# A change to a kernel

A Trainium2 kernel in raw Bass. Each change is traced through the code before it is run; then its result is given, and at the end why.

## The inputs

From the reference program:

~~~python
D_MODEL = 1024
BATCH = 1
SEQ = 128
DEPTH = 2
DEC_BATCH = 1
DEC_SEQ = 256
PAST_LEN = 128
GRID_W = 64
MOD_CHUNKS = 6
EPS = 1e-6
POOL_WIDTH = D_MODEL // 2
POOL_GROUPS = 4
POOL_GROUP_W = POOL_WIDTH // POOL_GROUPS
POOL_WINDOWS = (2, 4, 8, 16)
N_Q_HEADS = 8
N_KV_HEADS = 2
GQA_GROUP = N_Q_HEADS // N_KV_HEADS
HEAD_DIM = 64
ATTN_WIDTH = N_Q_HEADS * HEAD_DIM
KV_WIDTH = N_KV_HEADS * HEAD_DIM
WINDOW = 128
BLOCK = 128
ROPE_BASE = 10000.0
ATTN_SCALE = HEAD_DIM ** -0.5
SSD_HEADS = 16
SSD_HEADDIM = 64
SSD_INNER = SSD_HEADS * SSD_HEADDIM
SSD_GROUPS = 2
HEADS_PER_GROUP = SSD_HEADS // SSD_GROUPS
D_STATE = 128
CONV_W = 5
CHUNK = 128
CONV_CH = SSD_INNER + 2 * SSD_GROUPS * D_STATE
N_BRANCH = 3
D_FF = 4 * D_MODEL
IN_SIZES = (POOL_WIDTH, ATTN_WIDTH, KV_WIDTH, KV_WIDTH, SSD_INNER, CONV_CH, 2 * SSD_HEADS, N_BRANCH * D_MODEL)
IN_COLS = sum(IN_SIZES)
kernel_name = "hybrid_pool_swa_ssd_prefix_dit_step"
~~~

The reference program's inputs, by name, type and shape:

~~~text
x_prompt: float32 [1, 128, 1024]
x_sample: float32 [1, 256, 1024]
cache_k: float32 [1, 2, 128, 2, 64]
cache_v: float32 [1, 2, 128, 2, 64]
state_ssd: float32 [1, 2, 2, 16, 64, 128]
c: float32 [1, 1024]
c_ctx: float32 [1024]
w_mod: float32 [2, 1024, 6144]
b_mod: float32 [2, 6144]
norm1_g: float32 [2, 1024]
norm2_g: float32 [2, 1024]
w_in: float32 [2, 1024, 6944]
pool_w: float32 [2, 4, 128, 128]
pool_scale: float32 [2, 512]
w_pool_o: float32 [2, 512, 1024]
q_norm_g: float32 [2, 64]
k_norm_g: float32 [2, 64]
attn_sink: float32 [2, 8]
w_attn_o: float32 [2, 512, 1024]
conv_w: float32 [2, 5, 1536]
conv_b: float32 [2, 1536]
dt_bias: float32 [2, 2, 16]
a_log: float32 [2, 2, 16]
d_skip: float32 [2, 16]
ssd_norm_g: float32 [2, 1024]
w_ssd_o: float32 [2, 1024, 1024]
w_out: float32 [2, 1024, 1024]
w_mlp1: float32 [2, 1024, 4096]
w_mlp2: float32 [2, 4096, 1024]
~~~

## The kernel

This version passes the check below. Parts that the changes do not touch are left out, as marked.

~~~python
from contextlib import ExitStack
import numpy as np
import concourse.bass as bass
from concourse import mybir
F32 = mybir.dt.float32
F32R = mybir.dt.float32r
ALU = mybir.AluOpType
ACT = mybir.ActivationFunctionType
AX_X = mybir.AxisListType.X
P = 128
D = 1024
KT = D // P
DEPTH = 2
CTX = 128
LAT = 256
T = CTX + LAT
TT = T // P
EPS = 1e-6
HD = 64
NQ, NKV = 8, 2
NQK = NQ + NKV
# ... lines 22 to 25 left out
SH = 16
HG = 8
# ... lines 28 to 37 left out
CVW = CTX + 2 + LAT
PPW = 8 + CTX + 8 + LAT + 8
SEG = ((0, CTX), (CTX, T))
STEPS_OF = {"mod1": 1, "mod2": 1, "kvd": 3, "q": 3, "z": 3}
# ... lines 42 to 47 stand in the diff
LATE_AFTER = {6 + 4 * e: e for e in range(LATE)}
# ... lines 49 to 78 left out
        fill = [u for name, n in POOL_FILL + SSD_FILL for u in run(l, name, n)]
# ... lines 80 to 88 left out
ORDER = unit_order()
UNIT = {u: n for n, u in enumerate(ORDER)}
# ... lines 91 to 95 left out
RAW = 8
# ... lines 97 to 99 left out
for _n, (_l, _name, _i) in enumerate(ORDER):
    STEP_ENDS.append((STEP_ENDS[-1] if _n else 0) + STEPS_OF.get(_name, 2))
    _loads[_n % RAW] += 32 if _name == "kvd" else 16
    LOADS.append(_loads[_n % RAW])
# ... lines 104 to 109 stand in the diff
    def claim(tile, among=(0, 1, 2, 3)):
# ... lines 111 to 114 left out
        used[b] = tile
# ... lines 116 to 138 left out
        fill = [(name, i) for name, n in POOL_FILL for i in range(n)]
# ... lines 140 to 143 left out
GATES = {"gpa": 0, "gpb": 1, "gaa": 2, "gab": 3, "gsa": 4, "gsb": 5}
GATED = {"poa": 0, "pob": 1, "aoa": 2, "aob": 3, "so": 4}
# ... lines 146 to 152 stand in the diff
CONST_FIRST = CONST["upper"][0]
def constants():
    out = np.zeros((P, CONST_COLS), np.float32)
    r = np.arange(P)
    def put(name, value):
        a, b = CONST[name]
        out[:value.shape[0], a:b] = value.reshape(value.shape[0], -1)
# ... lines 160 to 167 left out
    rope = np.zeros((P, 2, 2, HD), np.float32)
    for t in range(2):
        pos = t * P + r
        for half, at in enumerate((pos // GRID_W, pos % GRID_W)):
# ... lines 172 to 176 left out
    edge = np.zeros((P, 4, 2, 8), np.float32)
    for g, w in enumerate(WINDOWS):
        for i in range(8):
            edge[:, g, 0, i] = w / (min(i + w // 2, CTX) - max(i - w // 2, 0))
            at = CTX - 8 + i
            edge[:, g, 1, i] = w / (min(at + w // 2, CTX) - max(at - w // 2, 0))
    put("edge", edge)
# ... lines 184 to 192 stand in the diff
                  norm2_g, w_in, pool_w, pool_scale, w_pool_o, q_norm_g, k_norm_g, attn_sink, w_attn_o, conv_w,
# ... lines 194 to 215 left out
    with ExitStack() as ctx:
        def sb(name, shape, dt=F32):
            return ctx.enter_context(nc.sbuf_tensor(name, shape, dt))
        def sb_two_types(name, name_r, shape):
            offset = (nc.sbuf_base + 31) // 32 * 32
            return sb(name, shape), nc.alloc_sbuf_tensor_at(name_r, shape, F32R, offset=offset)
        def sem(name):
            return ctx.enter_context(nc.semaphore(name))
        slots = [sb_two_types(f"raw{i}", f"wlo{i}", [P, 1024]) for i in range(RAW)]
        raw, wlo = [r[:] for r, _ in slots], [w[:] for _, w in slots]
        whi = sb("whi", [P, WS, 1024], F32R)
        xT = sb("xT", [P, KT, T])
        def rows_of(name):
# ... lines 229 to 235 stand in the diff
        blo += [lo[:] for _, lo in gate2_blo]
        arena_g = sb("arena_g", [P, 4 * T + KT * T])
        arena_s = sb("arena_s", [P, 7680])
# ... lines 239 to 247 left out
        tb = sb("tb", [P, 4, 392])
        rows_a = sb("rows_a", [100, P])
        rows_b = sb("rows_b", [48, P])
# ... lines 251 to 258 left out
        dts = sb("dts", [P, 14, TT * 2 * SH])
        small = sb("small", [P, 112])
        bank = [ctx.enter_context(nc.psum_tensor(f"bank{i}", [P, 512], F32)) for i in range(4)]
        seg_ps = ctx.enter_context(nc.psum_tensor("seg_ps", [P, 2, 512], F32))
        y_ps = ctx.enter_context(nc.psum_tensor("y_ps", [P, 2, 512], F32))
        aux = y_ps[:, 1, :]
        ybank = y_ps[:, 0, :]
        def const(name):
            a, b = CONST[name]
            return cst[:, a:b]
        ident, upper, lower, ones = const("ident"), const("upper"), const("lower"), const("ones")
# ... lines 270 to 277 stand in the diff
        crow = arena_s[0:16, 0:P]
        modrows = {(0, 1): arena_s[:, 3072:3584]}
        for at in ((0, 0), (1, 0), (1, 1)):
# ... lines 281 to 288 left out
        hot = const("hot")
# ... lines 290 to 295 left out
        ew = arena_s[:, 0:2048].rearrange("p (b h i) -> p b h i", b=2, h=HG)
# ... lines 297 to 307 left out
        cpad = arena_s[:, 6544:6544 + 2 * CPW].rearrange("p (j t) -> p j t", j=2)
# ... lines 309 to 321 stand in the diff
            return (pcol[:, 0:60].rearrange("p (w j) -> p w j", w=CONV_W), pcol[:, 60:72], pcol[:, 72:80], pcol[:, 80:88],
                    pcol[:, 88:92], pcol[:, 92:100], pcol[:, 100:148])
# ... lines 324 to 329 stand in the diff
        yhalf = small[:, 100:106]
# ... lines 331 to 334 left out
        raw_loaded = [sem(f"raw_loaded{i}") for i in range(RAW)]
        hi_ready, lo_ready, gemm_step = sem("hi_ready"), sem("lo_ready"), sem("gemm_step")
# ... lines 337 to 347 left out
        qkv_ready, qksq_ready, qkn_ready, qkrot_ready = (sem("qkv_ready"), sem("qksq_ready"), sem("qkn_ready"),
                                                         sem("qkrot_ready"))
        qkT_done, qkT_ready = sem("qkT_done"), sem("qkT_ready")
        scores_ready, nbias_ready, probs_exp, sexp_ready, probs_ready = (sem("scores_ready"), sem("nbias_ready"),
                                                            sem("probs_exp"), sem("sexp_ready"), sem("probs_ready"))
# ... lines 353 to 355 left out
        cpad_ready, conv_ready, silu_ready, xtm_done, xtm_ready = (sem("cpad_ready"), sem("conv_ready"),
# ... lines 357 to 373 stand in the diff
        gate_ready, gated_ready, merged_step, merged_full, m_hi, m_ready = (sem("gate_ready"), sem("gated_ready"),
# ... lines 375 to 391 left out
        def step_end(l, name, i, m=None):
            u = UNIT[l, name, i]
            return STEP_ENDS[u] if m is None else STEP_ENDS[u] - STEPS_OF.get(name, 2) + m + 1
# ... lines 395 to 425 left out
        def tm_cols(i):
            return slice(i * P, (i + 1) * P)
        CV = ((0, P), (CTX + 2, CTX + 2 + P), (CTX + 2 + P, CVW))
        @block.sync
        def _(sp):
            sp.dma_start(xbuf[:, 0, :], x_prompt.rearrange("b s d -> (b s) d")).then_inc(x_loaded, 16)
            sp.dma_start(xbuf[:, 1:3, :], x_sample.rearrange("b (t s) d -> s (b t) d", s=P)).then_inc(x_loaded, 16)
            sp.dma_start(cst[:, 0:CONST_FIRST], consts[:, 0:CONST_FIRST]).then_inc(const_loaded, 16)
            sp.dma_start(crow[0:8, :], c_ctx.rearrange("(r p) -> r p", p=P)).then_inc(cond_loaded, 16)
            sp.dma_start(crow[8:16, :], c.rearrange("b (r p) -> (b r) p", p=P)).then_inc(cond_loaded, 16)
            def issue(l, name, i, src, width):
                u = UNIT[l, name, i]
                nk = src.shape[0] // P
                if u >= RAW:
# ... lines 440 to 445 stand in the diff
                issue(l, name, i, w[k0:k0 + 512, c0:c0 + 256], 256)
            def mod(l, name, i):
                wide(l, name, i, w_mod_r, l * D + (i % 4) * 256, (i // 4 + (4 if name == "mod2" else 0)) * 512)
            def columns_in(l):
                if l:
                    sp.wait_ge(pcol_ready, l)
# ... lines 452 to 476 left out
            for l in range(DEPTH):
# ... lines 478 to 528 left out
                def store_states(g):
                    for e in range(2):
                        sp.wait_ge(state_staged, (l * 2 + g) * 2 + e + 1)
# ... lines 532 to 536 left out
                for r, (load, name, i) in enumerate(rounds):
                    load(name, i)
                    if r == 0:
# ... lines 540 to 545 stand in the diff
                        (gate_unit if name in GATES else out_unit)(name, i)
                        first_mod2("fill", fills.index((name, i)))
                    if name == "gaa":
                        sp.wait_ge(pmix_done, l * 4 + 4)
                        sp.wait_ge(conv_ready, l * 12 + 12)
                        load_states(0)
                    if name == "aob":
                        store_states(0)
                        sp.wait_ge(state_out, (l * 2 + 1) * 32)
# ... lines 555 to 608 left out
        def _(pe):
# ... lines 610 to 623 left out
            for l in range(DEPTH):
# ... lines 625 to 760 left out
                def x_transposes(j):
                    pe.wait_ge(silu_ready, l * 12 + j + 1)
                    if j == 0:
                        pe.wait_ge(qkv_ready, l * 6 + 6)
                    if j >= 2:
                        pe.wait_ge(xtm_ready, l * 10 + j - 1)
                    src = tb[:, 2 + j % 2, 0:CVW] if j < 8 else bc_cm[:, j - 8, :]
# ... lines 768 to 776 stand in the diff
                        if n >= 2:
# ... lines 778 to 780 left out
                        for i in range(4):
                            src = qk[:, n, tm_cols(i)] if n < TT else kdup[:, i, tm_cols(n - TT)]
                            ins = nc.tensor.transpose(qkT_at[n][:, tm_cols(i)], src, ident)
                        ins.then_inc(qkT_done, 1)
# ... lines 785 to 790 stand in the diff
                    if name == "xbc":
                        qk_transposes({7: (0, 1), 9: (2, 3), 10: (4,)}.get(i, ()))
                def scores(i):
                    t, hp = PAIRS[i]
                    a, b = (384, 512) if t == 0 else (0, 384)
                    if i >= 1:
                        pe.wait_ge(probs_exp, l * 24 + 2 * i)
                    for h in range(2):
                        part = slice(64 * h, 64 * h + 64)
                        ins = nc.tensor.matmul(seg_ps[:, h, 0:b - a], qT[part, hp, tm_cols(t)], kT[part, hp // 2, a:b],
                                               start=True, stop=t == 0)
                    if t:
                        at = P if t == 1 else 0
# ... lines 804 to 835 left out
                def fill(n=1, between=None):
                    for _ in range(n):
                        name, i = fillers[filled[0]]
                        filled[0] += 1
                        if name in GATES:
                            gemm_cm(name, i, ahi, alo, 4 * (i % 2), i % 2 == 0, i % 2 == 1, between=between)
                            continue
                        if name == "poa" and i == 0:
                            pe.wait_ge(pmix_ready, l * 4 + 4)
                        if name == "aoa" and i == 0:
                            pe.wait_ge(attn_ready, l * 12 + 12)
                        gemm_cm(name, i, bhi, blo, 4 if name[0] == "a" else 0, True, True, between=between)
# ... lines 848 to 858 left out
                for i in range(12):
                    fill(between=lambda: half_way(i))
# ... lines 861 to 894 stand in the diff
                        pe.wait_ge(attn_ready, l * 12 + 12)
                    if t or g:
                        pe.wait_ge(y_free, (l * 2 + g) * 3 + t)
                    for h in range(HG):
                        ins = nc.tensor.matmul(ybank[:, h * 64:h * 64 + 64], ew[:, (g + t) % 2, h, :],
                                               xbuf[:, t, (g * HG + h) * 64:(g * HG + h) * 64 + 64], start=h == 0, stop=h == 7,
                                               skip_group_check=True)
                    ins.then_inc(ydiag_done, 1)
                for g in range(2):
                    def state_sum(n, t):
                        single(g, n)
                        pe.wait_ge(dtxd_ready, (l * 2 + g) * 4 + n - 2)
                        nc.tensor.matmul(aux, b_tm[:, t, tm_cols(g)], dtxd[:, n - 3, :], start=True, stop=True).then_inc(aux_done, 1)
# ... lines 908 to 919 left out
                    def yoff(n, t, e, s):
                        single(g, n)
                        a, b = CV[t]
                        nc.tensor.matmul(aux, bc_cm[:, 2 + g, a:b], st[:, s, :], start=True, stop=True).then_inc(aux_done, 1)
                    def inner_products():
                        single(g, 0)
                        for t, (a, b) in enumerate(CV):
                            ins = nc.tensor.matmul(aux[:, tm_cols(t)], bc_cm[:, g, a:b], bc_cm[:, 2 + g, a:b], start=True, stop=True,
                                                   skip_group_check=True)
                        ins.then_inc(aux_done, 1)
                    slot = SSD_SLOTS[g]
                    if g:
# ... lines 932 to 958 stand in the diff
                    fill(slot[5])
                    fill(slot[8])
# ... lines 961 to 974 left out
                        mod_columns(0, 1)
# ... lines 976 to 982 stand in the diff
# ... lines 983 to 1042 left out
        def _(act):
# ... lines 1044 to 1058 left out
            for l in range(DEPTH):
# ... lines 1060 to 1062 left out
                def done(name, i, m=None, of=l):
                    act.wait_ge(gemm_step, step_end(of, name, i, m))
# ... lines 1065 to 1164 left out
                def first_tap(b):
                    for j in (2 * b, 2 * b + 1):
# ... lines 1167 to 1171 left out
                        nc.scalar.activation(tb[:, 2 + j % 2, 0:CVW], cpad[:, j % 2, 0:CVW], ACT.Identity, bias=convb[:, j:j + 1],
                                             scale=convw[:, 0, j:j + 1]).then_inc(tap_ready, 1)
# ... lines 1174 to 1178 left out
                def x_copies(b):
                    for j in (2 * b, 2 * b + 1):
# ... lines 1181 to 1183 left out
                        nc.scalar.copy(dst, src).then_inc(xtm_ready, 1)
                def pool_in(b):
                    ahead("pool", 2 * b + 1)
                    for m in range(2):
# ... lines 1188 to 1191 left out
                        nc.scalar.copy(pu[:, g, 16 + CTX:16 + T], src[:, CTX:T]).then_inc(pu_ready, 1)
                def kdup_rows():
                    act.wait_ge(qkrot_ready, l + 1)
                    act.wait_ge(param_loaded, (l + 1) * 9 * 16)
                    for n, src in enumerate((qk[:, 1, 512:640], qk[:, 2, 512:640], kvc[:, 0, :], qk[:, 0, 512:640])):
# ... lines 1197 to 1202 stand in the diff
                        if n < TT:
                            dst, src = qT[:, :, tm_cols(n)], qkT_at[n].rearrange("p (h t) -> p h t", h=4)
                        else:
                            dst, src = kT[:, n - TT, :], qkT_at[n]
                        nc.scalar.copy(dst, src).then_inc(qkT_ready, 1)
                if l == 0:
                    act.wait_ge(rest_loaded, 16)
                    for n, name in enumerate(("ident", "mask1", "mask2")):
                        nc.scalar.copy(mask_r[:, n, :], const(name)).then_inc(tri_ready, 1)
# ... lines 1212 to 1214 left out
                nc.scalar.activation(rsq, ssq, ACT.Sqrt, bias=eps, scale=1.0 / HD).then_inc(qkroot_ready, 1)
                for b in range(6):
# ... lines 1217 to 1222 stand in the diff
                        pool_in(0)
# ... lines 1224 to 1247 left out
                def gate_rows(name, i):
                    for m in range(2):
                        tile = i - 1 + m
                        at = GATES[name] * 4 + tile
# ... lines 1252 to 1265 left out
                def fill(n=1, between=None):
                    for _ in range(n):
                        name, i = filler[filled[0]]
                        filled[0] += 1
                        ahead(name, i)
                        if between:
                            between()
                        if name in GATES and i % 2 == 1:
                            gate_rows(name, i)
                fill()
                prob_exp(0)
                for i in range(12):
# ... lines 1278 to 1280 left out
                    nc.scalar.copy(probT[:, :, 0:n * P], y_ps[:, :, 0:n * P]).then_inc(pT_ready, 1)
                    if i < 11:
# ... lines 1283 to 1309 stand in the diff
                    act.wait_ge(aux_done, (l * 2 + g) * 11 + n + 1)
                    nc.scalar.copy(dst, aux).then_inc(signal, 1)
                    return signal
                for g in range(2):
                    def keep(n, dst, signal, value):
                        evac(g, n, dst, signal)
                        act.wait_ge(signal, value)
# ... lines 1317 to 1336 stand in the diff
                        i = 3 * n + t
# ... lines 1338 to 1417 left out
        def _(dve):
# ... lines 1419 to 1431 left out
            def link(ins):
                linked[0] += 1
                ins.then_inc(dve_link, 1)
                dve.wait_ge(dve_link, linked[0])
# ... lines 1436 to 1445 left out
            for l in range(DEPTH):
# ... lines 1447 to 1450 left out
                def done(name, i, m=None):
                    dve.wait_ge(gemm_step, step_end(l, name, i, m))
# ... lines 1453 to 1598 left out
                def qk_rope():
                    qkh = qk.rearrange("p t (h d) -> p t h d", d=HD)
                    rt = rtmp.rearrange("p t (h d) -> p t h d", d=HD)
                    for t in (1, 2):
# ... lines 1603 to 1606 left out
                        for j in range(2):
                            half = s[:, :, j, :].unsqueeze(1).to_broadcast([P, NQK, 2, 16])
# ... lines 1609 to 1615 left out
                def softplus():
                    dve.wait_ge(kvd_ready, (l + 1) * TT)
                    by_t = lambda v: v.rearrange("p (t h) -> p t h", t=TT)
                    wide = lambda v: v.unsqueeze(1).to_broadcast([P, TT, 2 * SH])
                    nc.vector.tensor_tensor(by_t(dtv), by_t(dtr), wide(dtb), ALU.add).then_inc(dt_step, 1)
                    dve.wait_ge(dt_step, l * 4 + 1)
                    nc.vector.scalar_tensor_tensor(dta, dtv, -1.0, dtv, ALU.mult, ALU.max).then_inc(dt_step, 1)
                    dve.wait_ge(dt_act, l * 4 + 1)
                    nc.vector.tensor_scalar(dtw, dte, 1.0, None, ALU.add).then_inc(dt_step, 1)
# ... lines 1625 to 1627 left out
                    link(nc.vector.reciprocal(dtd, dtd))
                    dve.wait_ge(dt_act, l * 4 + 3)
                    link(nc.vector.tensor_tensor(dtl, dtl, dtd, ALU.mult))
# ... lines 1631 to 1645 stand in the diff
                qk_norm()
# ... lines 1647 to 1692 left out
                def fill(n=1, between=None):
                    for _ in range(n):
                        name, i = filler[filled[0]]
                        filled[0] += 1
                        ahead(name, i)
                        if between and name not in GATED:
                            between()
                        if name not in GATED:
                            continue
                        half, attn = name[2] == "b", name[0] == "a"
                        for m in range(2):
                            k = 4 * half + 2 * i + m
                            at = 8 * attn + k
                            done(name, i, m)
                            gated(k, at, (l, name, 2 * i + m), mtmp if attn else merged[:, k, :], gate[k % 4] if attn else merged[:, k, :])
                            if attn:
                                dve.wait_ge(gated_ready, l * 24 + at + 1)
                                link(nc.vector.tensor_tensor(merged[:, k, :], merged[:, k, :], mtmp, ALU.add))
                            if m == 0 and between:
                                between()
# ... lines 1713 to 1722 left out
                for i in range(12):
# ... lines 1724 to 1732 left out
                    if i == 1 or i == 3:
# ... lines 1734 to 1758 stand in the diff
                def skip_columns(g):
                    diag = tb[:, 3, 0:T].rearrange("p (t n) -> p t n", t=TT)
                    link(nc.vector.tensor_tensor(diag, cbs[:], ident.unsqueeze(1).to_broadcast([P, TT, P]), ALU.mult))
                    link(nc.vector.tensor_reduce(cb_diag[:], diag, AX_X, ALU.add))
                    back = dta.rearrange("p (t e h) -> p t e h", t=TT, e=2)[:, :, 1, g * 8:g * 8 + 8]
                    link(nc.vector.tensor_tensor(skips[:, g], back, cb_diag[:].unsqueeze(2).to_broadcast([P, TT, HG]), ALU.mult))
# ... lines 1765 to 1771 stand in the diff
                def next_state(g, n, t, e, src, dst):
# ... lines 1773 to 1775 left out
                    nc.vector.tensor_tensor(st[:, dst, :], st[:, dst, :], aux, ALU.add).then_inc(aux_free, 1)
                def y_diag(g, t):
                    cols = slice(g * 512, g * 512 + 512)
                    dve.wait_ge(xd_ready, (l * 2 + g) * 3 + t + 1)
                    dve.wait_ge(ydiag_done, (l * 2 + g) * 3 + t + 1)
                    dve.wait_ge(dtxd_ready, (l * 2 + g) * 4 + (4, 2, 1)[t])
                    nc.vector.tensor_tensor(xbuf[:, t, cols], dtx[:, (g + t) % 2, :], ybank, ALU.add).then_inc(y_free, 1)
                    dve.wait_ge(y_free, (l * 2 + g) * 3 + t + 1)
# ... lines 1784 to 1789 left out
                for g in range(2):
                    def take_products():
# ... lines 1792 to 1794 left out
                        nc.vector.tensor_copy(cbs[:], aux[:, 0:T].rearrange("p (t n) -> p t n", t=TT)).then_inc(aux_free, 1)
                        dve.wait_ge(aux_free, (l * 2 + g) * 11 + 1)
                    slot = SSD_SLOTS[g]
# ... lines 1798 to 1804 left out
                    fill(slot[1])
                    weigh(g, 0)
# ... lines 1807 to 1814 stand in the diff
                    y_diag(g, 1)
# ... lines 1816 to 1938 left out
        def _(pool):
            pool_links = [0]
            def link(ins):
                pool_links[0] += 1
                ins.then_inc(pool_link, 1)
                pool.wait_ge(pool_link, pool_links[0])
# ... lines 1945 to 1957 left out
            for l in range(DEPTH):
                for g in range(4):
# ... lines 1960 to 1971 left out
                    for a, b in ((8, 8 + CTX), (16 + CTX, 16 + T)):
# ... lines 1973 to 1986 stand in the diff
                                                   xbuf[:, t, g * 512:g * 512 + 512].rearrange("p (h d) -> p h d", d=HD),
                                                   values.unsqueeze(2).to_broadcast([P, HG, HD]), ALU.mult)
                def skip_rows(g, t):
# ... lines 1990 to 1992 left out
                    if n >= 2:
                        pool.wait_ge(y_free, l * 6 + n - 1)
                    weighted(dtx[:, n % 2, :], skips[:, g, t, :], g, t).then_inc(xd_ready, 1)
                for g in range(2):
# ... lines 1997 to 2016 stand in the diff
                if l + 1 < DEPTH:
# ... lines 2018 to 2037 left out
~~~

## The check

Each version is built for the chip and then run in the instruction-level simulator with its race detector on. The run must end, and the outputs must be finite and agree with the reference within bounds. A version can fail by a data race, a semaphore race, a deadlock, NaN or inf, wrong values, a read of memory that it has not written, or a refusal by the build. The simulator fills memory that was never written with NaN and refuses most reads of bytes that still belong to an earlier tile. The race detector takes semaphore waits and drains, with what follows from them, as order. Queue order serves between TensorE's matmuls and transposes, except in the row-tile case below; on another engine it does not order a compute instruction's write after an earlier compute instruction's read, whatever the distance. It also counts as data races, when nothing orders them, two engines on one PSUM bank and 32-partition quadrant, reads included; two matmuls from different row tiles of one tiling mode into one bank and quadrant; and two Pool instructions in which different Q7 cores both read or both write the same 16 partitions, the cores being counted from each operand's start partition. A wait on an engine's compute instruction covers its earlier compute instructions. Most reads of SBUF or PSUM bytes last written under another tensor's name are refused, padding included.

## Change 1, to the kernel above

~~~diff
--- before.py
+++ after.py
@@ -42,6 +42,9 @@
 POOL_FILL = (("gpa", 4), ("gpb", 4), ("poa", 2), ("pob", 2))
 SSD_FILL = (("gaa", 4), ("aoa", 2), ("gab", 4), ("aob", 2), ("gsa", 4), ("gsb", 2))
 SSD_SLOTS = ((1, 1, 1, 1, 1, 1, 1, 1, 1), (1, 1, 1, 1, 1, 1, 1, 1, 0))
+FILLS = [(name, i) for name, n in POOL_FILL + SSD_FILL for i in range(n)]
+ROWS_AFTER = (11, 14, 16, 18, 23, 25)
+SUMS_AFTER = ("xbc", 4)
 MOD_GAP = 4
 MOD_START = 4
 LATE = 12
@@ -104,6 +107,7 @@
     if _name[0:3] != "mod":
         SPLIT.append(_n)
 SPLIT_AT = {u: n for n, u in enumerate(SPLIT)}
+ROWS_AT = {UNIT[(l,) + FILLS[f]] + RAW: (l, n) for l in range(DEPTH) for n, f in enumerate(ROWS_AFTER)}
 def tile_banks():
     banks, used = {}, {0: None, 1: None, 2: None, 3: None}
     lru = [0, 1, 2, 3]
@@ -146,7 +150,7 @@
 CONST = {}
 _c = 0
 for _name, _n in (("ident", P), ("ones", P), ("comb", 16), ("eps", 1), ("upper", P), ("lower", P), ("mask1", P), ("mask2", P),
-                  ("rope", 2 * 2 * HD), ("edge", 4 * 16), ("slot", 10), ("hot", 63), ("after", P)):
+                  ("rope", 2 * 2 * HD), ("edge", 4 * 16), ("hot", 63), ("after", P)):
     CONST[_name] = (_c, _c + _n)
     _c += _n
 CONST_COLS = _c
@@ -184,9 +188,6 @@
     put("after", (r[:, None] > r[None, :]).astype(np.float32))
     put("eps", np.full((P, 1), EPS, np.float32))
     put("hot", np.tile(np.eye(1, 63, 31, dtype=np.float32), (P, 1)))
-    kinds = np.zeros((6, 8), np.float32)
-    kinds[:, 0:4] = ((1, -1, -1, 1), (0, 1, 0, -1), (0, 0, 1, 1), (1, 1, 0, 0), (1, 1, 0, 0), (0, 0, 1, 1))
-    put("slot", np.concatenate([kinds[:, r % 32 // 4].T, (r[:, None] % 4 == np.arange(4)[None, :]).astype(np.float32)], 1))
     put("comb", np.tile(np.kron(np.eye(8), [[1, 0], [0, 1], [1, 0], [0, 1]]), (4, 1)).astype(np.float32))
     return out
 def backbone_step(nc, consts, x_prompt, x_sample, cache_k, cache_v, state_ssd, c, c_ctx, w_mod, b_mod, norm1_g,
@@ -229,7 +230,8 @@
             t = sb(name, [P, KT, T + 2], F32R)
             return t, [t[:, k, 0:T] for k in range(KT)]
         (ahi_all, ahi), (alo_all, alo) = rows_of("ahi"), rows_of("alo")
-        bhi_all, blo_low = sb("bhi", [P, KT, T], F32R), sb("blo", [P, 4, T], F32R)
+        ahead_rows, bhi_all = sb_two_types("ahead_rows", "bhi", [P, KT, T])
+        back_rows, blo_low = sb_two_types("back_rows", "blo", [P, 4, T])
         bhi, blo = [bhi_all[:, k, :] for k in range(KT)], [blo_low[:, k, :] for k in range(4)]
         gate2_blo = [sb_two_types(f"gate2_{k}", f"blo{k}", [P, T]) for k in range(4, 8)]
         gate2 = [g[:] for g, _ in gate2_blo]
@@ -270,8 +272,6 @@
         rope = const("rope").rearrange("p (t s d) -> p t s d", t=2, s=2)
         edge = const("edge").rearrange("p (g e i) -> p g e i", g=4, e=2)
         comb, eps = const("comb"), const("eps")
-        hi_part, full_part, keep_row, unit_row, keep_col, unit_col = (const("slot")[:, i:i + 1] for i in range(6))
-        own_head = const("slot")[:, 6:10]
         backward = const("after").bitcast(mybir.dt.int32)
         tri = (upper, lower)
         qkT_at = (ybank, aux, ybank, aux, ybank)
@@ -309,13 +309,9 @@
         mtmp = tb[:, 2, 0:T]
         rstd2 = arena_s[:, 0:T]
         sq_sum = arena_g[:, 0:T]
-        acs_hi = bhi_all[:, 2:4, :].rearrange("p k t -> p (k t)")
-        acs_col = bhi_all[:, 2:4, :].rearrange("p k t -> p (k t)").rearrange("p (i n) -> p i n", n=P)
-        acs_row = bhi_all[:, 0:2, :].rearrange("p k t -> p (k t)")
-        adt_slots = tb[:].rearrange("p a b -> p (a b)")[:, 0:6 * P]
-        acs_part = tb[:].rearrange("p a b -> p (a b)")[:, 0:6 * P]
-        log_slots = tb[:].rearrange("p a b -> p (a b)")[:, 6 * P:12 * P]
-        spread = blo_low[:].rearrange("p k t -> p (k t)")[:, 0:8 * P].rearrange("p (b h i) -> p b h i", b=2, h=4)
+        to_rows = (ahead_rows[:].rearrange("p k t -> p (k t)")[:, 0:HG * P],
+                   back_rows[:].rearrange("p k t -> p (k t)")[:, 0:HG * P])
+        acs_dram = nc.dram_tensor("acs_rows", (DEPTH, 2, TT * SH, P), F32).ap()
         ytmp = tb[:].rearrange("p a b -> p (a b)")[:, 0:512]
         def columns(l):
             pcol = pcols[:, l, :]
@@ -324,6 +320,13 @@
         qg, kg, sink = bcast[:, 0:64], bcast[:, 64:128], bcast[:, 128:136]
         dtb, alog, dskip = bcast[:, 136:168], bcast[:, 168:200], bcast[:, 200:216]
         (dtr, dtv, dta, dte, dtw, dtl, dtm, dtd, dtf, adt, acs, eac, etot, wdec) = [dts[:, i] for i in range(14)]
+        acs_total, total, lead = dts[:, 10:12].rearrange("p i n -> p (i n)"), eac, dtv
+        def by_dir(v, e):
+            return v.rearrange("p (e t h) -> p e t h", e=2, t=TT)[:, e]
+        def by_tile(v, e):
+            return v.rearrange("p (t e h) -> p t e h", t=TT, e=2)[:, :, e, :]
+        def head_at(t, e, g):
+            return e * TT * SH + t * SH + g * HG
         nsink, nmax, nbias, sadd, sexp = (small[:, 0:8], small[:, 8:10], small[:, 10:12], small[:, 12:14],
                                           small[:, 14:16])
         den, rden, ysum, yrs = small[:, 16:18], small[:, 18:20], small[:, 20:23], small[:, 24:27]
@@ -357,17 +360,17 @@
                                                    sem("silu_ready"), sem("xtm_done"), sem("xtm_ready"))
         pu_ready, pooled_ready, pmix_done, pmix_hi, pmix_ready = (sem("pu_ready"), sem("pooled_ready"),
                                                    sem("pmix_done"), sem("pmix_hi"), sem("pmix_ready"))
-        acsT_done, acsT_ready, rows_ready, spread_ready = (sem("acsT_done"), sem("acsT_ready"), sem("rows_ready"),
-                                                           sem("spread_ready"))
+        rows_ready, rows_stored, lead_ready, total_used = (sem("rows_ready"), sem("rows_stored"), sem("lead_ready"),
+                                                           sem("total_used"))
+        to_loaded = [sem(f"to_loaded{e}") for e in range(2)]
         dt_step, dt_act, adt_ready, cum_done, acs_ready, rem_ready, decay_ready, wdec_ready = (
             sem("dt_step"), sem("dt_act"), sem("adt_ready"), sem("cum_done"), sem("acs_ready"), sem("rem_ready"),
             sem("decay_ready"), sem("wdec_ready"))
         aux_done, aux_free = sem("aux_done"), sem("aux_free")
         skip_ready, dtxd_ready, xd_ready = sem("skip_ready"), sem("dtxd_ready"), sem("xd_ready")
         st_ready = sem("st_ready")
-        seg_taken = sem("seg_taken")
-        seg_done, exp_ready, w_ready, ydiag_done, y_free = (sem("seg_done"), sem("exp_ready"), sem("w_ready"),
-                                                            sem("ydiag_done"), sem("y_free"))
+        ahead_sum, back_sum, picked, exp_ready = sem("ahead_sum"), sem("back_sum"), sem("picked"), sem("exp_ready")
+        w_ready, ydiag_done, y_free = sem("w_ready"), sem("ydiag_done"), sem("y_free")
         state_loaded, state_staged, state_out = sem("state_loaded"), sem("state_staged"), sem("state_out")
         zs_ready, yz_ready, ysq_ready, yn_ready, ytrans, ssd_hi, ssd_ready = (sem("zs_ready"), sem("yz_ready"),
                           sem("ysq_ready"), sem("yn_ready"), sem("ytrans"), sem("ssd_hi"), sem("ssd_ready"))
@@ -440,6 +443,19 @@
                     sp.wait_ge(gemm_step, STEP_ENDS[u - RAW])
                 sp.dma_start(raw[u % RAW].rearrange("p (k n) -> p k n", k=1024 // width)[:, 0:nk, 0:src.shape[1]],
                              src.rearrange("(k p) n -> p k n", p=P)).then_inc(raw_loaded[u % RAW], 16)
+                if u in ROWS_AT:
+                    load_rows(*ROWS_AT[u])
+            def load_rows(l, n):
+                g, t = n // TT, n % TT
+                if n == 0:
+                    sp.wait_ge(rows_stored, (l + 1) * 32)
+                    sp.wait_ge(gemm_step, step_end(l, "pob", 1))
+                for e, used in enumerate((ahead_sum, picked)):
+                    if n:
+                        sp.wait_ge(used, l * 6 + n)
+                    src = acs_dram[l, e, t * SH + g * HG:t * SH + g * HG + HG, :]
+                    sp.dma_start(to_rows[e], src.rearrange("(o h) i -> o (h i)", o=1).to_broadcast([P, HG * P]))\
+                        .then_inc(to_loaded[e], 16)
             def wide(l, name, i, w, k0, c0):
                 issue(l, name, i, w[k0:k0 + 256, c0:c0 + 512], 512)
             def tall(l, name, i, w, k0, c0):
@@ -540,6 +556,9 @@
                         sp.wait_ge(qkn_ready, l + 1)
                         sp.dma_start(new_k_r[l * P:l * P + P, :], qk[:, 0, 512:640]).then_inc(kv_out, 16)
                         sp.dma_start(new_v_r[l * P:l * P + P, :], val[:, 0, :]).then_inc(kv_out, 16)
+                        sp.wait_ge(rows_ready, l + 1)
+                        for e, src in enumerate((rows_a[0:TT * SH, :], rows_b[:])):
+                            sp.dma_start(acs_dram[l, e], src).then_inc(rows_stored, 16)
                 fills = [(name, i) for name, n in POOL_FILL + SSD_FILL for i in range(n)]
                 for name, n in SSD_FILL:
                     for i in range(name == "gaa", n):
@@ -768,9 +787,22 @@
                     for t, (a, b) in enumerate(CV):
                         ins = nc.tensor.transpose(seg_ps[:, j % 2, tm_cols(t)], src[:, a:b], ident)
                     ins.then_inc(xtm_done, 1)
+                def decay_sums():
+                    pe.wait_ge(adt_ready, l + 1)
+                    pe.wait_ge(qkv_ready, l * 6 + 6)
+                    for e in range(2):
+                        nc.tensor.matmul(ybank[0:TT * SH, e * P:e * P + P], adt[:, e * TT * SH:(e + 1) * TT * SH], tri[e], start=True,
+                                         stop=True, skip_group_check=True)
+                    for e in range(2):
+                        a = 2 * P + e * TT * SH
+                        nc.tensor.matmul(ybank[:, a:a + TT * SH], tri[e], adt[:, e * TT * SH:(e + 1) * TT * SH], start=True, stop=True,
+                                         skip_group_check=True)
+                    nc.tensor.matmul(ybank[:, 2 * P + 96:2 * P + 192], ones, adt, start=True, stop=True, skip_group_check=True)\
+                        .then_inc(cum_done, 1)
                 def qk_transposes(tiles):
                     for n in tiles:
                         if n == 0:
+                            pe.wait_ge(acs_ready, l + 1)
                             pe.wait_ge(qkrot_ready, l + 1)
                             if l:
                                 pe.wait_ge(modc_ready, l * 2 + 2)
@@ -785,6 +817,8 @@
                 for name, i in IN_ORDER:
                     gemm_cm(name, i, ahi, alo, 4 * (i % 2), i % 2 == 0, i % 2 == 1)
                     first_mod2(name, i)
+                    if (name, i) == SUMS_AFTER:
+                        decay_sums()
                     if name == "xbc" and i >= 2 and i % 2:
                         x_transposes(i - 3)
                         x_transposes(i - 2)
@@ -861,34 +895,10 @@
                     prob_transposes(i)
                     if 0 <= i - MIX_ROUND < 4:
                         pool_mix(i - MIX_ROUND)
-                pe.wait_ge(adt_ready, l + 1)
-                pe.wait_ge(probs_exp, l * 24 + 24)
-                for i in range(6):
-                    ins = nc.tensor.matmul(seg_ps[:, i // 4, tm_cols(i % 4)], adt_slots[:, tm_cols(i)], tri[i % 2], start=True, stop=False,
-                                           skip_group_check=True)
-                    ins = nc.tensor.matmul(seg_ps[:, i // 4, tm_cols(i % 4)], log_slots[:, tm_cols(i)], ident, start=False, stop=True,
-                                           skip_group_check=True)
-                ins.then_inc(acsT_done, 1)
                 pv(11)
-                for t in range(TT):
-                    for e in range(2):
-                        at = t * 32 + e * 16
-                        nc.tensor.matmul(aux[:, at:at + 16], tri[e], adt[:, at:at + 16], start=True, stop=True,
-                                         skip_group_check=True)
-                ins = nc.tensor.matmul(aux[:, 96:192], ones, adt, start=True, stop=True, skip_group_check=True)
-                ins.then_inc(cum_done, 1)
                 def single(g, n):
                     if n or g:
                         pe.wait_ge(aux_free, (l * 2 + g) * 11 + n)
-                def seg(g, i):
-                    if i or g:
-                        pe.wait_ge(seg_taken, (l * 2 + g) * 6 + i)
-                    pe.wait_ge(spread_ready, (l * 2 + g) * 6 + i + 1)
-                    for half in range(2):
-                        part = slice(64 * g + 32 * half, 64 * g + 32 * half + 32)
-                        ins = nc.tensor.matmul(seg_ps[:, half, :], acs_row[part, tm_cols(i)],
-                                               spread[part, i % 2].rearrange("p h i -> p (h i)"), start=True, stop=True)
-                    ins.then_inc(seg_done, 1)
                 def ydiag(g, t):
                     pe.wait_ge(w_ready, (l * 2 + g) * 3 + t + 1)
                     if t == 0 and g == 0:
@@ -932,27 +942,20 @@
                         fill(slot[0], inner_products)
                     else:
                         fill(slot[0])
-                        pe.wait_ge(decay_ready, l + 1)
                         inner_products()
-                    seg(g, 0)
                     first_mod2("fill", (13, 22)[g])
                     pe.wait_ge(state_loaded, (l * 2 + g + 1) * 32)
                     transposes4(1, stage[:, 1])
-                    seg(g, 1)
                     fill(slot[1])
                     transposes4(2, stage[:, 2])
-                    seg(g, 2)
                     fill(slot[2])
                     ydiag(g, 0)
                     state_sum(3, 2)
-                    seg(g, 3)
                     fill(slot[3])
                     state_sum(4, 1)
                     fill(slot[4])
-                    seg(g, 4)
                     end_state(5, 0)
                     ydiag(g, 1)
-                    seg(g, 5)
                     if g == 0:
                         first_mod2("fill", 17)
                     end_state(6, 1)
@@ -976,7 +979,6 @@
                 for i in range(2, 4):
                     gemm_cm("gsb", i, ahi, alo, 4 * (i % 2), i % 2 == 0, i % 2 == 1)
                 pe.wait_ge(yn_ready, l * TT + TT)
-                pe.wait_ge(seg_taken, (l + 1) * 12)
                 pe.wait_ge(aux_free, (l + 1) * 22)
                 pe.wait_ge(modc_ready, l * 2 + 2)
                 spare = (seg_ps[:, 0, :], seg_ps[:, 1, :], ybank, aux)
@@ -1197,6 +1199,11 @@
                         nc.scalar.copy(kdup[:, n, :].rearrange("p (h a d) -> p h a d", h=2, a=2),
                                        src.rearrange("p (h d) -> p h d", h=2).unsqueeze(2).to_broadcast([P, 2, 2, 64]))\
                             .then_inc(kdup_ready, 1)
+                def decay_copies():
+                    act.wait_ge(cum_done, l + 1)
+                    nc.scalar.copy(rows_a[0:TT * SH, :], ybank[0:TT * SH, 0:P])
+                    nc.scalar.copy(rows_b[:], ybank[0:TT * SH, P:2 * P]).then_inc(rows_ready, 1)
+                    nc.scalar.copy(acs_total, ybank[:, 2 * P:2 * P + 192]).then_inc(acs_ready, 1)
                 def qk_copies(tiles):
                     for n in tiles:
                         act.wait_ge(qkT_done, l * 5 + n + 1)
@@ -1217,6 +1224,8 @@
                     conv_in(b)
                     if b:
                         x_copies(b - 1)
+                    if b == 2:
+                        decay_copies()
                     first_tap(b)
                     qk_copies({3: (0, 1), 4: (2, 3), 5: (4,)}.get(b, ()))
                     if b == 0:
@@ -1283,27 +1292,25 @@
                         prob_exp(i + 1)
                     if 0 <= i - MIX_ROUND < 4:
                         pool_round(i - MIX_ROUND)
-                act.wait_ge(acsT_done, l + 1)
-                done("pob", 1)
-                acsT = seg_ps[:].rearrange("p b n -> p (b n)")[:, 0:6 * P]
-                nc.scalar.copy(acs_hi, acsT).then_inc(acsT_ready, 1)
-                nc.scalar.activation(acs_part, acsT, ACT.Copy, scale=full_part).then_inc(acsT_ready, 1)
                 attn_round(11)
-                act.wait_ge(cum_done, l + 1)
-                nc.scalar.copy(acs, aux[:, 0:96]).then_inc(acs_ready, 1)
-                nc.scalar.activation(eac, aux[:, 0:96], ACT.Exp).then_inc(acs_ready, 1)
-                nc.scalar.activation(etot, aux[:, 96:192], ACT.Exp).then_inc(acs_ready, 1)
                 act.wait_ge(rem_ready, l + 1)
                 nc.scalar.activation(wdec, dtm, ACT.Exp).then_inc(decay_ready, 1)
-                def seg_copy(g, t):
-                    act.wait_ge(seg_done, (l * 2 + g) * 6 + 2 * t + 1)
-                    n = g * 3 + t
-                    if n >= 2:
+                nc.scalar.activation(etot, total, ACT.Exp).then_inc(total_used, 1)
+                act.wait_ge(total_used, l + 1)
+                nc.scalar.activation(eac, acs, ACT.Exp).then_inc(decay_ready, 1)
+                act.wait_ge(lead_ready, l + 1)
+                def row_sum(g, t, e):
+                    n = g * TT + t
+                    act.wait_ge(to_loaded[e], (l * 6 + n + 1) * 16)
+                    if n >= 2 and e == 0:
                         act.wait_ge(ydiag_done, l * 6 + n - 1)
-                    nc.scalar.copy(ew[:, (g + t) % 2].rearrange("p h i -> p (h i)"), seg_ps[:].rearrange("p b n -> p (b n)"))\
-                        .then_inc(seg_taken, 1)
-                def seg_exp(g, t):
-                    act.wait_ge(seg_taken, (l * 2 + g) * 6 + 2 * t + 2)
+                    for h in range(HG):
+                        row = to_rows[e][:, tm_cols(h)]
+                        a = head_at(t, e, g) + h
+                        ins = nc.scalar.activation(row if e else ew[:, n % 2, h, :], row, ACT.Identity, bias=lead[:, a:a + 1])
+                    ins.then_inc((ahead_sum, back_sum)[e], 1)
+                def decay_exp(g, t):
+                    act.wait_ge(picked, l * 6 + g * TT + t + 1)
                     rows = ew[:, (g + t) % 2].rearrange("p h i -> p (h i)")
                     nc.scalar.activation(rows, rows, ACT.Exp).then_inc(exp_ready, 1)
                 def evac(g, n, dst, signal):
@@ -1317,20 +1324,23 @@
                         act.sem_inc(aux_free, 1)
                     slot = SSD_SLOTS[g]
                     fill(slot[0])
-                    seg_copy(g, 0)
+                    row_sum(g, 0, 0)
                     keep(1, st[:, 0, :], st_ready, (l * 2 + g) * 2 + 1)
-                    seg_exp(g, 0)
+                    row_sum(g, 0, 1)
                     fill(slot[1])
                     keep(2, st[:, 1, :], st_ready, (l * 2 + g) * 2 + 2)
-                    seg_copy(g, 1)
+                    decay_exp(g, 0)
                     fill(slot[2])
-                    seg_exp(g, 1)
+                    row_sum(g, 1, 0)
+                    row_sum(g, 1, 1)
                     fill(slot[3])
+                    decay_exp(g, 1)
                     fill(slot[4])
-                    seg_copy(g, 2)
+                    row_sum(g, 2, 0)
                     keep(5, stage[:, 1, :], state_staged, (l * 2 + g) * 2 + 1)
-                    seg_exp(g, 2)
+                    row_sum(g, 2, 1)
                     keep(6, stage[:, 2, :], state_staged, (l * 2 + g) * 2 + 2)
+                    decay_exp(g, 2)
                     fill(slot[5] + slot[8] + slot[6] + slot[7])
                 def z_squares(n):
                     for t in range(TT):
@@ -1631,15 +1641,18 @@
                     link(nc.vector.tensor_tensor(dtl, dtl, dtm, ALU.add))
                     link(nc.vector.tensor_tensor(dtl, dtl, dte, ALU.mult))
                     link(nc.vector.scalar_tensor_tensor(dta, dtv, 0.0, dtl, ALU.max, ALU.add))
-                    link(nc.vector.scalar_tensor_tensor(by_t(adt), by_t(dta), -1.0, wide(dtf[:, 0:32]), ALU.mult, ALU.mult))
+                    for e in range(2):
+                        ins = nc.vector.scalar_tensor_tensor(by_dir(adt, e), by_tile(dta, e), -1.0, dtf[:, e * SH:e * SH + SH].unsqueeze(1)
+                                                             .to_broadcast([P, TT, SH]), ALU.mult, ALU.mult)
+                    ins.then_inc(adt_ready, 1)
                     nc.vector.tensor_scalar(dtm, dta, 1.2e-38, None, ALU.max).then_inc(dt_step, 1)
-                def slot_columns():
-                    nc.vector.memset(log_slots, 0.0)
-                    each = lambda v, n: v.rearrange("p (i h) -> p i h", h=4).unsqueeze(2).to_broadcast([P, 24, n, 4])
-                    link(nc.vector.tensor_copy(adt_slots.rearrange("p (i s h) -> p i s h", s=8, h=4), each(adt, 8)))
+                def decay_columns():
                     dve.wait_ge(dt_act, l * 4 + 4)
-                    nc.vector.tensor_scalar(log_slots.rearrange("p (i s h) -> p i s h", s=8, h=4)[:, :, 2:4, :], each(dtw, 2), -1.0,
-                                            None, ALU.mult).then_inc(adt_ready, 1)
+                    dve.wait_ge(acs_ready, l + 1)
+                    nc.vector.tensor_tensor(dtm, total, acs, ALU.subtract).then_inc(rem_ready, 1)
+                    for e in range(2):
+                        ins = nc.vector.tensor_tensor(by_dir(lead, e), by_tile(dtw, e), by_dir(acs, e), ALU.subtract)
+                    ins.then_inc(lead_ready, 1)
                 softplus()
                 ahead("q", 3)
                 ahead("xbc", 0)
@@ -1734,25 +1747,20 @@
                         pooled(2 + i // 2)
                     if i >= 7:
                         fill()
-                    if i == 10:
-                        slot_columns()
-                dve.wait_ge(acsT_ready, l * 2 + 2)
-                link(nc.vector.scalar_tensor_tensor(acs_row, acs_hi.bitcast(F32), hi_part, acs_part, ALU.mult, ALU.add))
-                nc.vector.tensor_scalar(acs_hi, acs_row.bitcast(F32), keep_col, unit_col, ALU.mult, ALU.add).then_inc(rows_ready, 1)
-                dve.wait_ge(rows_ready, l * 2 + 1)
-                nc.vector.tensor_scalar(acs_row, acs_row.bitcast(F32), keep_row, unit_row, ALU.mult, ALU.add).then_inc(rows_ready, 1)
+                    if i == 3:
+                        decay_columns()
                 attn_rest(11)
-                dve.wait_ge(acs_ready, l * 3 + 3)
-                nc.vector.tensor_tensor(dtm, aux[:, 96:192], acs, ALU.subtract).then_inc(rem_ready, 1)
-                dve.wait_ge(decay_ready, l + 1)
-                nc.vector.tensor_tensor(wdec, wdec, dta, ALU.mult).then_inc(wdec_ready, 1)
+                dve.wait_ge(decay_ready, l * 2 + 2)
+                for e in range(2):
+                    ins = nc.vector.tensor_tensor(by_dir(wdec, e), by_dir(wdec, e), by_tile(dta, e), ALU.mult)
+                ins.then_inc(wdec_ready, 1)
                 def pick(g, t):
-                    dve.wait_ge(seg_taken, (l * 2 + g) * 6 + 2 * t + 1)
-                    dve.wait_ge(seg_done, (l * 2 + g) * 6 + 2 * t + 2)
+                    dve.wait_ge(ahead_sum, l * 6 + g * 3 + t + 1)
+                    dve.wait_ge(back_sum, l * 6 + g * 3 + t + 1)
                     nc.vector.copy_predicated(ew[:, (g + t) % 2], backward.unsqueeze(1).to_broadcast([P, HG, P]),
-                                              seg_ps[:].rearrange("p b (h i) -> p (b h) i", i=P)).then_inc(seg_taken, 1)
+                                              to_rows[1].rearrange("p (h i) -> p h i", i=P)).then_inc(picked, 1)
                 def weigh(g, t):
-                    dve.wait_ge(exp_ready, (l * 2 + g) * 3 + t + 1)
+                    dve.wait_ge(exp_ready, l * 6 + g * 3 + t + 1)
                     rows = ew[:, (g + t) % 2]
                     nc.vector.tensor_tensor(rows, rows, cbs[:, t, :].unsqueeze(1).to_broadcast([P, HG, P]), ALU.mult)\
                         .then_inc(w_ready, 1)
@@ -1765,7 +1773,7 @@
                     nc.vector.tensor_tensor(skips[:, g], skips[:, g], dskip[:, g * 8:g * 8 + 8].unsqueeze(1)
                                             .to_broadcast([P, TT, HG]), ALU.add).then_inc(skip_ready, 1)
                 def per_head(values, t, e, g):
-                    a = t * 32 + e * 16 + g * 8
+                    a = head_at(t, e, g)
                     return values[:, a:a + 8].unsqueeze(2).to_broadcast([P, HG, HD])
                 def heads(rows):
                     return rows.rearrange("p (h d) -> p h d", d=HD)
@@ -1807,8 +1815,8 @@
                     fill(slot[2])
                     pick(g, 1)
                     next_state(g, 3, 2, 1, 1, 3)
+                    fill(slot[3])
                     weigh(g, 1)
-                    fill(slot[3])
                     next_state(g, 4, 1, 0, 0, 2)
                     y_diag(g, 0)
                     fill(slot[4])
@@ -1973,14 +1981,6 @@
                         ends = s[:, a:b].rearrange("p (e i) -> p e i", i=8)[:, ::(b - a) // 8 - 1, :]
                         ins = nc.gpsimd.tensor_tensor(ends, ends, edge[:, g], ALU.mult)
                     ins.then_inc(pwin_ready, 1)
-                def spread_rows(g, i):
-                    if i >= 2 or g:
-                        pool.wait_ge(seg_done, (l * 2 + g) * 6 + i - 1)
-                    nc.gpsimd.tensor_tensor(spread[:, i % 2], acs_col[:, i, :].bitcast(F32).unsqueeze(1).to_broadcast([P, 4, P]),
-                                            own_head.unsqueeze(2).to_broadcast([P, 4, P]), ALU.mult).then_inc(spread_ready, 1)
-                pool.wait_ge(rows_ready, l * 2 + 2)
-                spread_rows(0, 0)
-                spread_rows(0, 1)
                 pool.wait_ge(wdec_ready, l + 1)
                 def weighted(dst, values, g, t):
                     return nc.gpsimd.tensor_tensor(dst.rearrange("p (h d) -> p h d", d=HD),
@@ -1997,20 +1997,13 @@
                     def to_end(buf, t, e, n):
                         if n is not None:
                             pool.wait_ge(aux_done, (l * 2 + g) * 11 + n)
-                        a = t * 32 + e * 16 + g * 8
+                        a = head_at(t, e, g)
                         weighted(dtxd[:, buf, :], wdec[:, a:a + 8], g, t).then_inc(dtxd_ready, 1)
-                    if g:
-                        spread_rows(g, 0)
-                        spread_rows(g, 1)
-                    spread_rows(g, 2)
                     to_end(0, 2, 1, None if g == 0 else -11 + 6)
                     to_end(1, 1, 0, None if g == 0 else -11 + 7)
-                    spread_rows(g, 3)
                     skip_rows(g, 0)
                     skip_rows(g, 1)
-                    spread_rows(g, 4)
                     to_end(0, 0, 0, 4)
-                    spread_rows(g, 5)
                     to_end(1, 0, 1, 5)
                     skip_rows(g, 2)
                 square_sum(l, 1)
~~~

### Trace

1. Hunks in order.
 - FILLS, `ROWS_AFTER` and `SUMS_AFTER` are new. `ROWS_AT` maps a unit number to a (layer, n) row load.
 - The "slot" constant goes.
 - `bhi` and `blo` get F32 twins, `ahead_rows` and `back_rows`.
 - The `acs_*` and `spread` views go; `to_rows` and DRAM `acs_dram` arrive.
 - dts views: `acs_total` (10 and 11), `total` = eac, `lead` = dtv, direction-major indexing.
 - Semaphores: rows_stored, lead_ready, total_used, to_loaded[2], ahead_sum, back_sum and picked replace the acsT, spread and seg ones.
 - SP: `load_rows` inside `issue`; row stores at `r == 0`.
 - PE: `decay_sums` after xbc 4 into ybank; acsT, cum and `seg` matmuls removed.
 - ACT: `decay_copies`, `row_sum` and `decay_exp` replace the seg copies.
 - DVE: `decay_columns`, new `pick`, weigh moved after `fill(slot[3])`.
 - Pool: `spread_rows` removed.

2. Aliased names. `to_rows[0]` covers the first 1024 of 3072 floats per partition of bhi (tiles 0 to 2); `to_rows[1]` covers the first 1024 of 1536 of blo. Could a pool GEMM still read them? poa and pob use k offset 0, so they do. `load_rows` with n = 0 waits `step_end(l, "pob", 1)`, and aoa starts at tile 4. The DMA writes every byte that `row_sum` reads, under the F32 name. This closes.

3. Layout. `adt` is now (e, t, h). `adt[:, e*48:(e+1)*48]` as stationary operand gives 48 rows by 128 columns, row t*16+h. ACT puts these in `rows_a[0:48]` and `rows_b`, and SP stores them at `acs_dram[l, e]`. The load takes rows t*16+g*8 to +8, and `head_at` is e*48+t*16+g*8. The ybank columns used are 0:256, 256:352 and 352:448, within 512. Copying 256:448 into dts 10 and 11 yields acs, then total. The order agrees everywhere.

4. decay_sums ordering. Does anything still read ybank? It waits adt_ready (DVE) and qkv_ready. The earlier `x_transposes(0)` and `(1)` at xbc 3 have waited silu_ready too. The modc_ready wait guards only `qk_transposes` for l = 1; the modulation reader's lines are left out, so no claim rests there. Afterwards `qk_transposes` waits acs_ready, which follows all three ACT reads. ACT reaches `decay_copies` at b = 2 after `x_copies(1)`, which needs PE at xbc 5; PE needs nothing from `decay_copies` before xbc 7. No cycle here.

5. rows_a and rows_b also carry parameter rows. `columns_in(1)` waits pcol_ready, but its call and the copies are left out, so nothing is concluded.

6. dts reuse. `lead` overwrites dtv after `softplus` has read it. `total` shares eac: etot reads total, total_used is waited, then eac is written. DVE's read of total is covered by rem_ready. The removed Pool wait on rows_ready served only `spread_rows`. These close.

7. Row buffer reuse. Load n waits `ahead_sum >= l*6+n` and `picked >= l*6+n`. For n = 1 that is the first ahead sum and first pick, the last readers of buffers 0 and 1. `row_sum` rewrites `to_rows[1]` in place on ACT; `pick` waits back_sum. `row_sum` with n >= 2 waits ydiag_done n-1 before rewriting `ew[:, n % 2]`, and (g+t)%2 equals (3g+t)%2. No data race found.

8. Now the SP queue, which is in order. FILLS numbering: gpa 0–3, gpb 4–7, poa 8–9, pob 10–11, gaa 12–15, aoa 16–17, gab 18–21, aob 22–23, gsa 24–27, gsb 28–29. With ROWS_AFTER (11, 14, 16, 18, 23, 25) and RAW = 8, loads hang on the units eight after pob1, gaa2, aoa0, gab0, aob1 and gsa1. With no modulation units between:
 - n = 0: fill 19, gab1.
 - n = 1: fill 22, aob0.
 - n = 2: fill 24, gsa0.
 - n = 3: fill 26, gsa2.

9. Can load n = 1 block SP fatally? At aob0 it waits ahead_sum 1 and picked 1 of that layer. These need n = 0 rows (issued at gab1), lead_ready, ACT past fill 13, and `keep(1)`, whose state load was issued after gaa. Units through fill 22 have been issued, so PE is fed. That wait resolves.

10. Load n = 2 sits behind something else. The SP loop's outer body says, after the units of a name: `if name == "aob": store_states(0)`. `store_states` does `sp.wait_ge(state_staged, (l * 2 + g) * 2 + e + 1)`. So after aob1 and before gsa0, SP waits for state_staged l*4+1.

11. Who raises it? ACT's `keep(5, stage[:, 1, :], state_staged, ...)`. In the new ACT order the line before it is `row_sum(g, 2, 0)`, whose first act is `act.wait_ge(to_loaded[e], (l * 6 + n + 1) * 16)` with n = 2. In layer 1 that is (6+2+1)*16 = 144, reached only when `load_rows(1, 2)` has been issued. By step 8 that belongs to gsa0, after `store_states(0)`. SP waits for ACT, and ACT waits for a DMA that SP has not issued.

12. Can an inserted unit move load n = 2 earlier? In layer 0, `first_mod2("fill", ...)` may insert mod2 units between aoa0 and aob1. One such unit makes aoa0+8 equal aob1 or an earlier unit, ahead of the store, so layer 0 can get through; its exact table is left out. In layer 1, PE waits `modc_ready, l * 2 + 2` = 4 at the first `qk_transposes`, after xbc 7. The modulation of the last layer is thus finished before any fill, and there is no layer 2 to prepare. Nothing printed can sit between: aoa1, gab0–3, aob0, aob1 are +1 to +7, and gsa0 is +8.

13. Could PE or another engine release it? state_staged for g = 0 comes only from the two `keep` calls behind `row_sum(0, 2, 0)`. `load_rows` is called only from `issue`. The earlier seg version had no SP dependence before `keep(5)`, so this cycle is new.

14. Weighing. Layout, aliases and buffer reuse hold where printed; the ybank and rows_a questions rest on lines left out. The SP and ACT cycle is certain in layer 1 on every schedule, given that no modulation unit falls among its fills. The forecast is that the run would stop with SP at `store_states(0)` and ACT at `row_sum(0, 2, 0)`.

Verdict before the run: it deadlocks (chance of passing: 10 in 100).

### Result

The version deadlocked.

~~~text
DeadlockException: Deadlock detected!
simulate(): machine quiescent with 6 timeline(s) still parked — deadlock:
  Core 0: SP waits for ACT, ACT waits for SP.
  Core 0: SP is stuck at I-726 (DMACopy, kernel.py:549): state_staged (Sem193) is 4 and must be >= 5. ACT I-11567 (TensorCopy, kernel.py:1318) would add 1, but comes 9 instructions after I-11557, where ACT is stuck; 3 more instructions would add to it.
  Core 0: ACT is stuck at I-11557 (EventSemaphore, just before kernel.py:1310): to_loaded0 (Sem169) is 128 and must be >= 144. SP I-735 (DMACopy, kernel.py:457) would add 16, but comes 5 instructions after I-726, where SP is stuck; 3 more instructions would add to it.
  Core 0: PL is stuck at I-15546 (TensorTensor, kernel.py:1986): aux_done (Sem179) is 28 and must be >= 29. PE I-6844 (Matmult, kernel.py:922) would add 1, but comes 4 instructions after I-6840, where PE is stuck; 15 more instructions would add to it.
  Core 0: PE is stuck at I-6840 (EventSemaphore, just before kernel.py:922): aux_free (Sem180) is 27 and must be >= 28. ACT I-11569 (EventSemaphore, just before kernel.py:1310) would add 1, but comes 10 instructions after I-11557, where ACT is stuck; 16 more instructions would add to it.
  Core 0: DVE is stuck at I-14534 (EventSemaphore, just before kernel.py:1760): ahead_sum (Sem185) is 8 and must be >= 9. ACT I-11565 (Activation, kernel.py:1310) would add 1, but comes 8 instructions after I-11557, where ACT is stuck; 3 more instructions would add to it.
~~~

## Trying a fix

Steps 10 to 12 found this fault: SP waits for `state_staged` 5 in `store_states(0)`, and ACT for `to_loaded0` 144 before `keep(5)`. `load_rows(1, 2)` must precede the store; entry 15 in `ROWS_AFTER` places it at aob1, the last unit before it.

~~~diff
--- before.py
+++ after.py
@@ -44,5 +44,5 @@
 SSD_SLOTS = ((1, 1, 1, 1, 1, 1, 1, 1, 1), (1, 1, 1, 1, 1, 1, 1, 1, 0))
 FILLS = [(name, i) for name, n in POOL_FILL + SSD_FILL for i in range(n)]
-ROWS_AFTER = (11, 14, 16, 18, 23, 25)
+ROWS_AFTER = (11, 14, 15, 18, 23, 25)
 SUMS_AFTER = ("xbc", 4)
 MOD_GAP = 4
~~~

At aob1 SP waits for the sums and pick of row load 1. ACT and DVE reach these after fill 15, whose GEMM the issue of aob1 already awaits, and load 1 goes out at aob0. So load 2 is issued, both `keep` calls run and the store proceeds. The buffer waits are unchanged. The main risk is load 5, tied to the unit eight after gsb... fill 25 (gsa1): the later state store stands in left-out lines and could repeat the cycle. Chance of passing: 77 in 100.

The patched version passed the check.

The pass confirms that row load 2, issued with aob1 in layer 1 (in layer 0 modulation units may place it earlier), lets the state staging and both layers finish; the patched version was not run on a chip. The patch cures the fault and undoes no part of the change. In layer 1 SP now waits for the second ahead sum and the second pick, those of row load 1, one unit earlier. Moving `store_states(0)`, together with the wait for `state_out` and the `load_states(1)` that follow it, behind gsa0 might also serve, untried. In the forecast "eight after gsb... fill 25 (gsa1)" has a stray gsb: fill 25 is gsa1. Its worry over load 5 rested on left-out lines and did not come true.

## Why change 1 failed

SP takes its waits in program order, by the code and the message, so a load that ACT needs before it can satisfy a wait of SP has to stand ahead of that wait. Before the change ACT reached `keep(5)` through `seg_copy(g, 2)`, which waited for PE's `seg_done`, not for a queued load. A chip would hang too (not run): the Trainium skill on debugging hangs names an unsatisfiable set of semaphore waits as a cause.

The trace in hindsight. The forecast of the trace was right. Steps 8, 10 and 11 decided it.

Step 13 goes too far in "had no SP dependence before `keep(5)`": before the change PE already waited for `state_loaded`, which SP's loads raise, ahead of `keep(1)`, and the weights came from SP as well. What is new is a dependence on a load queued behind `store_states(0)`.

Step 12's layer 0 escape and its claim that modulation is finished rest on left-out lines; the message agrees, since the stop is in layer 1. The doubts left in steps 4 and 5 about ybank and `rows_a` are settled for the simulator by the patched version's pass.

To carry over. When a change makes an engine wait on a DMA issued from an in-order queue, number the issue points and check that none sits behind a wait which that same engine, or one that depends on it, can satisfy only after the DMA; check every layer, since inserted units can hide it in one.
